# A change to a kernel

A Trainium2 kernel in raw Bass. Each change is traced through the code before it is run; then its result is given, and at the end why.

## The inputs

From the reference program:

~~~python
D_MODEL = 1024
BATCH = 1
SEQ = 512
DEPTH = 2
CHUNK = 64
Q_BLOCK = 128
N_EVEN = (DEPTH + 1) // 2
N_ODD = DEPTH // 2
CONV_WIDTH = D_MODEL // 2
CONV_KERNEL = 31
RWKV_WIDTH = D_MODEL // 2
RWKV_HEAD = 64
RWKV_HEADS = RWKV_WIDTH // RWKV_HEAD
DECAY_LORA = 64
AAA_LORA = 64
GATE_LORA = 160
RWKV_IN = 3 * RWKV_WIDTH + DECAY_LORA + AAA_LORA + GATE_LORA
EVEN_IN = 2 * CONV_WIDTH + RWKV_IN
DIFF_HEADS = 8
DIFF_HEAD_DIM = 64
DIFF_V_DIM = 2 * DIFF_HEAD_DIM
DIFF_WIDTH = DIFF_HEADS * DIFF_V_DIM
ROPE_DIM = DIFF_HEAD_DIM // 4
ROPE_THETA = 500000.0
PEER_HEADS = 8
PEER_KEYS = 128
PEER_EXPERTS = PEER_KEYS * PEER_KEYS
PEER_QDIM = 256
PEER_HALF = PEER_QDIM // 2
PEER_TOPK = 16
PEER_TOKEN_BLOCK = 128
NORM_EPS = 1e-6
LN_EPS = 1e-5
RWKV_GN_EPS = 64e-5
kernel_name = "hybrid_conv_rwkv7_diffattn_peer_trunk"
~~~

The reference program's inputs, by name, type and shape:

~~~text
x: float32 [1, 512, 1024]
c: float32 [1, 1024]
positions: int32 [1, 512]
ada_w: float32 [2, 1024, 6144]
ada_b: float32 [2, 6144]
norm_mix_g: float32 [2, 1024]
norm_ffn_g: float32 [2, 1024]
hyb_w_in: float32 [1, 1024, 2848]
conv_w: float32 [1, 31, 512]
conv_b: float32 [1, 512]
conv_ln_g: float32 [1, 512]
conv_ln_b: float32 [1, 512]
rwkv_mu: float32 [1, 1824]
rwkv_w0: float32 [1, 512]
rwkv_w2: float32 [1, 64, 512]
rwkv_a0: float32 [1, 512]
rwkv_a2: float32 [1, 64, 512]
rwkv_g2: float32 [1, 160, 512]
rwkv_k_k: float32 [1, 512]
rwkv_k_a: float32 [1, 512]
rwkv_r_k: float32 [1, 8, 64]
rwkv_ln_g: float32 [1, 512]
rwkv_ln_b: float32 [1, 512]
hyb_w_out: float32 [1, 1024, 1024]
diff_w_qkv: float32 [1, 1024, 3072]
diff_lq1: float32 [1, 64]
diff_lk1: float32 [1, 64]
diff_lq2: float32 [1, 64]
diff_lk2: float32 [1, 64]
diff_subln_g: float32 [1, 128]
diff_w_out: float32 [1, 1024, 1024]
peer_w_q: float32 [2, 1024, 2048]
peer_subkeys: float32 [2, 2, 128, 128]
peer_u: float32 [2, 16384, 1024]
peer_v: float32 [2, 16384, 1024]
final_g: float32 [1024]
~~~

## The kernel

This version passes the check below. Parts that the changes do not touch are left out, as marked.

~~~python
import math
from contextlib import ExitStack
import numpy as np
import concourse.bass as bass
from concourse import mybir
F32 = mybir.dt.float32
I32 = mybir.dt.int32
U32 = mybir.dt.uint32
ALU = mybir.AluOpType
ACT = mybir.ActivationFunctionType
AX = mybir.AxisListType
P = 128
D = 1024
S = 512
KD = D // P
TB = S // P
COLS = 512
RING = 2
PAGE = 2048
PAGES = 14
TILES = 4
CONV_K = 31
EVEN_IN = 2848
HEAD = 64
CH = 64
NC = S // CH
DIFF_HEADS = 8
HALF_ROPE = 8
ROPE_THETA = 500000.0
KEYS = 128
TOPK = 16
PEER_HEADS = 8
SLOTS = PEER_HEADS * TOPK
EXPERTS = KEYS * KEYS
GROUP = 8
# ... lines 36 to 39 left out
class Core:
    def __init__(self, nc, stack, A):
        self.nc, self.stack, self.A = nc, stack, A
        self.open_sems = []
        self.turns_sp, self.turns_pe, self.turns_act, self.turns_dve, self.turns_pool = (
            stack.enter_context(nc.semaphore("turns_" + n)) for n in ("sp", "pe", "act", "dve", "pool"))
        self.x = self.sb("x_res", [P, TB, D])
        self.h = self.sb("h_tok", [P, TB, D])
        self.hT = self.sb("h_chan", [P, KD, S])
        self.mod = self.sb("mod_rows", [P, 6, D])
        self.gain = self.sb("gain_row", [P, D])
        self.pages = self.sb("pages", [P, PAGES, PAGE])
        self.ident = self.sb("ident", [P, P])
        self.small = self.sb("small", [P, 64])
        self.cond = self.sb("cond", [P, KD, P])
        self.rows = self.sb("c_rows", [P, 1, P])
        self.psum = stack.enter_context(nc.psum_tensor("banks", [P, 8, COLS], F32))
    def sb(self, name, shape, dtype=F32):
        return self.stack.enter_context(self.nc.sbuf_tensor(name, shape, dtype))
    def sem(self, name):
        self.open_sems.append(self.nc.alloc_semaphore(name))
        return self.open_sems[-1]
# ... lines 62 to 64 left out
            def _(pool):
                self.nc.clear_and_free_semaphores(self.open_sems)
        self.open_sems = []
    def page(self, first, count=1):
        return self.pages[:, first:first + count, :].rearrange("p a b -> p (a b)")
# ... lines 70 to 73 left out
def over(ap, shape, axis):
    return ap.unsqueeze(axis).broadcast_to(shape)
def row(vec):
    return vec.unsqueeze(0).broadcast_to([P, vec.shape[0]])
def setup(core, stream):
    nc, A = core.nc, core.A
    c_loaded, ident_steps = core.sem("c_loaded"), core.sem("ident_steps")
    core.x_loaded = core.sem("x_loaded")
    x_loaded = core.x_loaded
    with nc.Block() as block:
        @block.sync
        def _(sp):
            sp.dma_start(core.rows[0:KD, 0, :], A["c"].rearrange("a (k p) -> (a k) p", p=P)).then_inc(c_loaded, 16)
            stream.start(sp)
            sp.dma_start(core.mod[:, :, :].rearrange("p a b -> p (a b)"), row(A["ada_b"][0])).then_inc(x_loaded, 16)
            sp.dma_start(core.x[:, :, :], A["x"][0].rearrange("(b p) d -> p b d", p=P)).then_inc(x_loaded, 16)
            sp.wait_ge(c_loaded, 16)
        @block.gpsimd
        def _(pool):
            pool.memset(core.ident[:, :], 0.0).then_inc(ident_steps, 1)
            pool.wait_ge(ident_steps, 1)
            pool.affine_select(out=core.ident[:, :], in_=core.ident[:, :], compare_op=ALU.not_equal, fill=1.0,
                               base=0, pattern=[[-1, P]], channel_multiplier=1).then_inc(ident_steps, 1)
            pool.wait_ge(ident_steps, 2)
def columns(core, name, cols, rows, blocks):
    nc = core.nc
    loaded, cleared, turned = core.sem(name + "_loaded"), core.sem(name + "_cleared"), core.sem(name + "_turned")
    count = sum(len(b) for b in blocks)
    with nc.Block() as block:
        @block.vector
        def _(dve):
            dve.memset(rows[:, :, :], 0.0).then_inc(cleared, 1)
            dve.wait_ge(turned, len(blocks))
            for b in range(len(blocks)):
                dve.tensor_copy(cols[:, b, :], core.psum[:, b, 0:P])
        @block.sync
        def _(sp):
            sp.wait_ge(cleared, 1)
            for b, parts in enumerate(blocks):
                for first, src in parts:
                    sp.dma_start(rows[first:first + src.shape[0], b, 0:src.shape[1]], src).then_inc(loaded, 16)
        @block.tensor
        def _(pe):
            pe.wait_ge(loaded, 16 * count)
# ... lines 118 to 127 stand in the diff
    def start(self, sp):
        for s in range(RING):
            self.load(sp, s, s, COLS)
def weight_stream(core, stream, product, evacuate, engine="vector", first_wait=None):
    name = stream.name
    chunk_done, half_free = core.sem(name + "_chunk_done"), core.sem(name + "_half_free")
    reader_turns = core.turns_dve if engine == "vector" else core.turns_act
    n_cols = stream.w.shape[2]
    pairs = n_cols // COLS // RING
    rest = [(c, min(COLS, n_cols - c * COLS)) for c in range(pairs * RING, (n_cols + COLS - 1) // COLS)]
    with core.nc.Block() as block:
        @block.sync
        def _(sp):
            def load(c, s, width):
                sp.wait_ge(chunk_done, c + 1)
                sp.sem_inc(core.turns_sp, 1)
                stream.load(sp, c, s, width)
            if pairs > 1:
                with sp.Fori(1, pairs) as i:
                    for s in range(RING):
                        load(i * RING + s, s, COLS)
            for c, width in rest:
                load(c, c % RING, width)
        @block.tensor
        def _(pe):
            pe.sem_inc(chunk_done, RING)
            def multiply(c, i, s, width):
                pe.wait_ge(stream.loaded[s], (i + 1) * 16)
                pe.wait_ge(half_free, c + 1)
                product(pe, s, width).then_inc(chunk_done, 1)
# ... lines 158 to 162 left out
        def reader(e):
            e.sem_inc(half_free, RING)
            if first_wait is not None:
                e.wait_ge(first_wait[0], first_wait[1])
            def read(c, s, width):
                e.wait_ge(chunk_done, c + RING + 1)
# ... lines 169 to 189 left out
def channel_products(core, rhs):
# ... lines 191 to 206 left out
def first_adaln(core, stream):
    silu_done, turned = core.sem("c_silu_done"), core.sem("c_turned")
    column = core.small[:, 0:KD]
    with core.nc.Block() as block:
        @block.tensor
        def _(pe):
            pe.transpose(core.psum[:, 0, 0:KD], core.rows[0:KD, 0, :], core.ident[0:KD, 0:KD]).then_inc(turned, 1)
        @block.scalar
        def _(act):
            act.wait_ge(turned, 1)
            act.activation(column, core.psum[:, 0, 0:KD], ACT.Silu).then_inc(silu_done, 1)
        @block.vector
        def _(dve):
            dve.wait_ge(silu_done, 1)
            dve.tensor_copy(core.cond[:, :, :], over(column, [P, KD, P], 2))
    mod = core.mod[:, :, :].rearrange("p a b -> p (a b)")
    def evacuate(dve, c, s, width):
        cols = bass.ds(c * COLS, COLS)
        dve.tensor_tensor(mod[:, cols], core.psum[:, TB * s, :], mod[:, cols], ALU.add)
    weight_stream(core, stream, adaln_products(core, stream), evacuate, first_wait=(core.x_loaded, 32))
def norm(core, name, g, shift=None, scale=None, stream=None, late=None):
    nc = core.nc
    g_loaded, squares, var_ready, root, block_done, turned, late_done = (
        core.sem(f"{name}_{n}") for n in
# ... lines 231 to 234 left out
    with nc.Block() as block:
        @block.sync
        def _(sp):
            sp.dma_start(core.gain[:, :], row(g)).then_inc(g_loaded, 16)
            if late is not None:
                sp.dma_start(late[0], late[1]).then_inc(late_done, 16)
            if stream is not None:
                stream.start(sp)
            if late is not None:
                sp.wait_ge(late_done, 16)
# ... lines 245 to 285 left out
        def _(pe):
            for k in range(KD):
                for b in range(TB):
                    last = pe.transpose(core.psum[:, k, b * P:(b + 1) * P], core.h[:, b, k * P:(k + 1) * P],
                                        core.ident[:, :])
                last.then_inc(turned, 1)
        @block.vector
        def _(dve):
            for k in range(0, KD, 2):
                dve.wait_ge(turned, k + 1)
                dve.tensor_copy(core.hT[:, k, :], core.psum[:, k, :])
        @block.scalar
        def _(act):
            for k in range(1, KD, 2):
                act.wait_ge(turned, k + 1)
                act.copy(core.hT[:, k, :], core.psum[:, k, :])
def residual(core, stream, gate):
    tmp = core.page(4).rearrange("p (a b) -> p a b", a=TB)
    def evacuate(dve, c, s, width):
        cols = bass.ds(c * COLS, COLS)
        for b in range(TB):
            dve.tensor_tensor(tmp[:, b, :], core.psum[:, TB * s + b, :], gate[:, cols], ALU.mult)
        dve.drain()
        for b in range(TB):
            dve.tensor_tensor(core.x[:, b, cols], core.x[:, b, cols], tmp[:, b, :], ALU.add)
    weight_stream(core, stream, token_products(core, core.hT), evacuate)
Z_VALUE, Z_GATE, Z_R, Z_K, Z_V, Z_LOW = range(4, 10)
MU_ROWS = 15
VECTORS = ["rwkv_w0", "rwkv_a0", "rwkv_k_k", "rwkv_k_a", "rwkv_r_k", "rwkv_ln_g", "rwkv_ln_b",
           "conv_b", "conv_ln_g", "conv_ln_b"]
def even_in(core, stream):
    z = core.page(4, 6).rearrange("p (a b) -> p a b", b=S)
    def evacuate(act, c, s, width):
        for j in range((width + P - 1) // P):
            m = min(P, width - j * P)
            act.copy(z[0:m, bass.ds(c * TILES + j, 1), :].squeeze(1), core.psum[0:m, TB * s + j, :])
    weight_stream(core, stream, channel_products(core, core.hT), evacuate, engine="scalar")
def even_parameters(core, own):
    nc, A = core.nc, core.A
    cols = own.enter_context(nc.sbuf_tensor("even_cols", [P, 2, P], F32))
    rows = core.page(0).rearrange("p (a b) -> p a b", b=P)[:, 0:2, :]
    mu = A["rwkv_mu"][0]
    full = (MU_ROWS - 1) * P
    parts = [(0, mu[0:full].rearrange("(a b) -> a b", b=P)), (MU_ROWS - 1, mu[full:].unsqueeze(0))]
# ... lines 330 to 335 left out
    def par(name, tile):
        at = tile if name == "mu" else MU_ROWS + VECTORS.index(name) * TILES + tile
# ... lines 338 to 341 left out
def conv_module(core, par, tap, later):
# ... lines 343 to 353 left out
    ring = core.page(10, 4).rearrange("p (s k n) -> p s k n", s=RING, k=KD)
# ... lines 355 to 361 left out
    chunk_done, row_ready = core.sem("later_chunk_done"), core.sem("later_row_ready")
    with nc.Block() as block, ExitStack() as rows:
# ... lines 364 to 366 left out
        def _(sp):
            def load(c, s):
                cols = bass.ds(c * COLS, COLS)
                sp.dma_start(ring[:, s, :, :], ada_w[:, :, cols]).then_inc(w_loaded[s], 16)
                sp.dma_start(bias[0:1, s, :], ada_b[:, cols]).then_inc(b_loaded[s], 16)
# ... lines 372 to 390 left out
        def _(pool):
            pool.memset(one_row, 1.0)
            pool.memset(ones, 1.0 / COLS)
            pool.memset(u[:, :, 0:PAD], 0.0)
            pool.drain().then_inc(ones_set, 1)
        @block.scalar
        def _(act):
# ... lines 398 to 411 left out
            for t in range(TILES):
                act.wait_ge(normed, t + 1)
                act.activation(core.hT[:, t, :], acc[:, t, :], ACT.Silu, bias=par("conv_ln_b", t),
                               scale=par("conv_ln_g", t))
# ... lines 416 to 471 left out
    nc, A = core.nc, core.A
# ... lines 473 to 483 left out
    loaded, ones_set, mixed, low_act, w_sum, a_sum, g_sum, w_read, a_read = (
        core.sem("f_" + n) for n in
        ("loaded", "ones_set", "mixed", "low_act", "w_sum", "a_sum", "g_sum", "w_read", "a_read"))
    kk_sq, ss_sum, ss_read, root, cum_done, exps, rk_ready, rk_sum, kk_done, exp_read = (
        core.sem("f_" + n) for n in
        ("kk_sq", "ss_sum", "ss_read", "root", "cum_done", "exps", "rk_ready", "rk_sum", "kk_done", "exp_read"))
# ... lines 490 to 493 left out
        def _(sp):
            for dst, src in ((w2, A["rwkv_w2"][0]), (a2, A["rwkv_a2"][0]), (g2, A["rwkv_g2"][0][0:P, :]),
                             (g2b, A["rwkv_g2"][0][P:, :])):
                sp.dma_start(dst, src).then_inc(loaded, 16)
# ... lines 498 to 647 left out
        def _(pool):
            for n in range(2):
                half = slice(n * CH, (n + 1) * CH)
                pool.iota(bits[half, 0, :], [[0, CH]], base=0, channel_multiplier=1)
                pool.iota(bits[half, 1, :], [[1, CH]], base=0, channel_multiplier=0)
                pool.drain()
            pool.drain().then_inc(iotas, 1)
# ... lines 655 to 705 left out
def rwkv_inverse(core, level):
# ... lines 707 to 711 left out
    PER_BANK = COLS // CH
    GROUPS = TILES
    x_copied, masked, z_done, z_read, x_done, x_read = (
        core.sem("inv_" + n) for n in ("x_copied", "masked", "z_done", "z_read", "x_done", "x_read"))
    wide = "p (n t) -> p n t"
# ... lines 717 to 719 left out
        return dve.tensor_tensor(group(mT, g).rearrange(wide, t=CH), group(mabT, g).rearrange(wide, t=CH),
                                 at_level.broadcast_to([P, PER_BANK, CH]), ALU.mult)
# ... lines 722 to 802 left out
    state_ready, rhs_done, rhs_read, u_done, u_read, s_done, y_done, y_read = (
        core.sem("s_" + n) for n in
        ("state_ready", "rhs_done", "rhs_read", "u_done", "u_read", "s_done", "y_done", "y_read"))
# ... lines 806 to 849 left out
        def _(act):
            for c in range(NC):
                act.wait_ge(y_done, c + 1)
                act.copy(y[:, c, :, :], ps(4 + c % 2)).then_inc(y_read, 1)
# ... lines 854 to 892 left out
        def _(act):
            act.wait_ge(var_ready, 1)
            act.activation(stat[:, 1, :], stat[:, 1, :], ACT.Sqrt).then_inc(root, 1)
# ... lines 896 to 909 left out
        par, tap = even_parameters(core, own)
# ... lines 911 to 927 left out
    def evacuate(act, c, s, width):
        for b in range(TB):
            act.copy(qkv[:, b, bass.ds(c * COLS, COLS)], core.psum[:, TB * s + b, :])
    weight_stream(core, stream, token_products(core, core.hT), evacuate, engine="scalar")
def rotary(core):
    nc, A = core.nc, core.A
# ... lines 934 to 941 left out
    heads = qkv_view(core)[:, :, 0:2 * D].rearrange("p b (m f) -> p b m f", f=HEAD)
    part = [core.page(1)[:, k * maps * HALF_ROPE:(k + 1) * maps * HALF_ROPE]
            .rearrange("p (m f) -> p m f", f=HALF_ROPE) for k in range(4)]
    loaded, angles, sines = core.sem("rope_loaded"), core.sem("rope_angles"), core.sem("rope_sines")
    steps = np.arange(0, 2 * HALF_ROPE, 2, dtype=np.float32) / np.float32(2 * HALF_ROPE)
    freqs = np.float32(1.0) / np.power(np.float32(ROPE_THETA), steps)
    with nc.Block() as block:
        @block.sync
        def _(sp):
            with nc.allow_non_contiguous_dma("one position for each partition"):
                sp.dma_start(pos_i, A["positions"][0].rearrange("(b p) -> p b", p=P)).then_inc(loaded, 16)
        @block.vector
        def _(dve):
# ... lines 955 to 980 left out
            for b in range(TB):
                first, second = heads[:, b, :, 0:HALF_ROPE], heads[:, b, :, HALF_ROPE:2 * HALF_ROPE]
# ... lines 983 to 991 left out
        def _(act):
            act.wait_ge(angles, 1)
            act.activation(sin, sin, ACT.Sin)
            act.activation(cos, cos, ACT.Sin)
            act.drain().then_inc(sines, 1)
def turn_qk(core):
# ... lines 998 to 1000 left out
    turned, even_read, odd_read = core.sem("qk_turned"), core.sem("qk_even_read"), core.sem("qk_odd_read")
# ... lines 1002 to 1013 left out
        def _(dve):
            for t in range(0, tiles, 2):
                dve.wait_ge(turned, t + 1)
                dve.tensor_copy(qk[:, t, :], core.psum[:, t % 8, :]).then_inc(even_read, 1)
        @block.scalar
        def _(act):
            for t in range(1, tiles, 2):
                act.wait_ge(turned, t + 1)
                act.copy(qk[:, t, :], core.psum[:, t % 8, :]).then_inc(odd_read, 1)
def differential(core, lambda_init):
    nc, A = core.nc, core.A
# ... lines 1025 to 1041 left out
    scale = HEAD ** -0.5
    with nc.Block() as block:
        @block.sync
        def _(sp):
            for n, name in enumerate(("diff_lq1", "diff_lk1", "diff_lq2", "diff_lk2")):
                sp.dma_start(lam_rows[:, n, :], row(A[name][0])).then_inc(lam_loaded, 16)
# ... lines 1048 to 1062 left out
        def _(pe):
            def scores(head, i):
                n, j, keys = head * TB + i, i % 2, (i + 1) * P
# ... lines 1066 to 1110 left out
        def _(act):
            act.wait_ge(dots, 1)
            act.activation(dot, dot, ACT.Exp).then_inc(lam_exps, 1)
            act.sem_inc(scores_free, 2)
            act.sem_inc(turned_read, 2)
            def exps(head, i):
                n, j, keys = head * TB + i, i % 2, (i + 1) * P
                act.wait_ge(max_ready, n + 1)
                act.sem_inc(core.turns_act, 1)
# ... lines 1120 to 1123 left out
                act.sem_inc(scores_free, 1)
            def copy_turned(head, i):
                n, j = head * TB + i, i % 2
                act.wait_ge(turned, n + 3)
                act.sem_inc(core.turns_act, 1)
                act.wait_ge(out_done, n + 1)
                act.sem_inc(core.turns_act, 1)
# ... lines 1131 to 1142 left out
        def _(dve):
# ... lines 1144 to 1149 left out
            dve.drain().then_inc(dots, 1)
# ... lines 1151 to 1158 left out
            def maxima(head, i):
                n, j, keys = head * TB + i, i % 2, (i + 1) * P
# ... lines 1161 to 1166 left out
            def combine(head, i):
                n, j, keys = head * TB + i, i % 2, (i + 1) * P
# ... lines 1169 to 1180 left out
            def take_out(head, i):
# ... lines 1182 to 1184 left out
                dve.tensor_copy(core.h[:, i, bass.ds(head * P, P)], core.psum[:, 6 + j, 0:P]).then_inc(out_free, 1)
# ... lines 1186 to 1198 left out
def sub_norm(core, lambda_init, stream):
    nc, A = core.nc, core.A
# ... lines 1201 to 1205 left out
    g_loaded, var_ready, root = core.sem("sub_g_loaded"), core.sem("sub_var_ready"), core.sem("sub_root")
    with nc.Block() as block:
        @block.sync
        def _(sp):
            sp.dma_start(g, row(A["diff_subln_g"][0])).then_inc(g_loaded, 16)
            stream.start(sp)
        @block.vector
        def _(dve):
# ... lines 1214 to 1222 left out
            dve.tensor_scalar(g, g, 1.0 - lambda_init, None, ALU.mult)
            dve.drain()
            dve.tensor_tensor(o, o, over(stat, [P, groups, P], 2), ALU.mult)
            dve.drain()
            dve.tensor_tensor(o, o, over(g, [P, groups, P], 1), ALU.mult)
        @block.scalar
        def _(act):
            act.wait_ge(var_ready, 1)
            act.activation(stat, stat, ACT.Sqrt).then_inc(root, 1)
def odd_mixer(core, l, w_qkv):
    lambda_init = 0.8 - 0.6 * math.exp(-0.3 * l)
    w_out = Stream(core, "w_out1", core.A["diff_w_out"][0])
    qkv_products(core, w_qkv)
    rotary(core)
    turn_qk(core)
    differential(core, lambda_init)
    sub_norm(core, lambda_init, w_out)
    turn(core, "attention_out")
    residual(core, w_out, core.mod[:, 2, :])
# ... lines 1242 to 1285 stand in the diff
    dve.drain()
    for r in range(len(rows)):
        dve.max_index(index[r][:, 0:8], best[r][:, 0:8], rows[r])
        dve.match_replace(work[r], best[r][:, 0:8], rows[r], LEAST)
    dve.drain()
    for r in range(len(rows)):
        dve.max(best[r][:, 8:16], work[r])
    dve.drain()
# ... lines 1294 to 1332 stand in the diff
            else:
                dve.tensor_scalar(digit, top_at, TOPK - 1, None, ALU.bitwise_and)
# ... lines 1335 to 1488 stand in the diff
                bank = 2 * (b % 2)
                if b >= 2:
                    pe.wait_ge(y_read, b - 1)
# ... lines 1492 to 1502 stand in the diff
                        last.then_inc(v_used, 1)
                for half in range(2):
                    last = pe.matmul(core.psum[:, bank + half, :], zeros, core.h[:, 0, half * COLS:(half + 1) * COLS],
# ... lines 1506 to 1515 stand in the diff
        core.later = nc.dram_tensor("adaln_row1", (1, 6 * D), F32, kind="Internal").ap()
        ada0 = Stream(core, "ada0", A["ada_w"][0])
        setup(core, ada0)
        first_adaln(core, ada0)
        w_in = Stream(core, "w_in", A["hyb_w_in"][0])
        norm(core, "norm_mix0", A["norm_mix_g"][0], core.mod[:, 0, :], core.mod[:, 1, :], w_in)
        even_mixer(core, w_in)
        core.retire()
        mod = core.mod[:, :, :].rearrange("p a b -> p (a b)")
        later = core.later.broadcast_to([P, 6 * D])
        peer(core, 0, (mod[:, 0:5 * D], later[:, 0:5 * D]))
        core.retire()
        w_qkv = Stream(core, "qkv", A["diff_w_qkv"][0])
        norm(core, "norm_mix1", A["norm_mix_g"][1], core.mod[:, 0, :], core.mod[:, 1, :], w_qkv,
             late=(mod[:, 5 * D:], later[:, 5 * D:]))
        odd_mixer(core, 1, w_qkv)
        core.retire()
        peer(core, 1)
        core.retire()
        norm(core, "final", A["final_g"])
        stored = core.sem("stored")
        with nc.Block() as block:
            @block.sync
            def _(sp):
                sp.dma_start(out[0].rearrange("(b p) d -> p b d", p=P), core.h[:, :, :]).then_inc(stored, 16)
                sp.wait_ge(stored, 16)
# ... lines 1542 to 1546 left out
def kernel(**inputs):
# ... lines 1548 to 1550 left out
    arrays, A = {}, {}
    for name in _INS:
        a = np.ascontiguousarray(inputs[name])
        arrays[f"in_{name}"] = a
        A[name] = nc.dram_tensor(f"in_{name}", a.shape, mybir.dt.from_np(a.dtype), kind="ExternalInput").ap()
# ... lines 1556 to 1559 left out
~~~

## The check

Each version is built for the chip and then run in the instruction-level simulator with its race detector on. The run must end, and the outputs must be finite and agree with the reference within bounds. A version can fail by a data race, a semaphore race, a deadlock, NaN or inf, wrong values, a read of memory that it has not written, or a refusal by the build. The simulator fills memory that was never written with NaN and refuses most reads of bytes that still belong to an earlier tile.

## Change 1, to the kernel above

~~~diff
--- before.py
+++ after.py
@@ -118,10 +118,10 @@
             for b in range(len(blocks)):
                 pe.transpose(core.psum[:, b, 0:P], rows[:, b, :], core.ident[:, :]).then_inc(turned, 1)
 class Stream:
-    def __init__(self, core, name, w):
+    def __init__(self, core, name, w, first_page=0):
         self.core, self.name = core, name
         self.w = w.rearrange("(k p) n -> p k n", p=P)
-        self.ring = core.page(0, 4).rearrange("p (s k n) -> p s k n", s=RING, k=KD)
+        self.ring = core.page(first_page, 4).rearrange("p (s k n) -> p s k n", s=RING, k=KD)
         self.loaded = [core.sem(f"{name}_w_loaded{s}") for s in range(RING)]
     def load(self, sp, c, s, width):
         sp.dma_start(self.ring[:, s, :, 0:width], self.w[:, :, bass.ds(c * COLS, width)]).then_inc(self.loaded[s], 16)
@@ -1242,44 +1242,18 @@
 SIDES = 2 * PEER_HEADS
 LEAST = -3.0e38
 QUARTERS = 4
+QUARTER_SIDES = SIDES // QUARTERS
+QUARTER_SLOTS = SLOTS // QUARTERS
+QUARTER_GROUPS = QUARTER_SLOTS // GROUP
+LAG = 2
 def peer_views(core):
-    sel = core.page(12)[:, 0:2 * TB * SLOTS].rearrange("p (a b s) -> p a b s", a=2, b=TB)
-    return sel[:, 0, :, :].bitcast(U32), sel[:, 1, :, :]
-def peer_scores(core, l, stream):
-    nc, A = core.nc, core.A
-    name = f"peer{l}"
-    qT = core.page(4, 4).rearrange("p (a t) -> p a t", t=S)
-    def evacuate(act, c, s, width):
-        for j in range(TILES):
-            act.copy(qT[:, bass.ds(c * TILES + j, 1), :].squeeze(1), core.psum[:, TB * s + j, :])
-    weight_stream(core, stream, channel_products(core, core.hT), evacuate, engine="scalar")
-    keysT = core.page(1)[:, 0:2 * KEYS].rearrange("p (a b) -> p a b", a=2)
-    rows = core.page(0)[:, 0:2 * KEYS].rearrange("p (a b) -> p a b", a=2)
-    columns(core, name + "_keys", keysT, rows, [[(0, A["peer_subkeys"][l][side])] for side in range(2)])
-    scores = core.page(8, 4).rearrange("p (b n k) -> p b n k", b=TB, n=SIDES)
-    done, even_read, odd_read = (core.sem(f"{name}_{n}") for n in ("scored", "even_read", "odd_read"))
-    with nc.Block() as block:
-        @block.tensor
-        def _(pe):
-            for n in range(SIDES):
-                if n >= 8:
-                    pe.wait_ge((even_read, odd_read)[n % 2], (n - 8) // 2 + 1)
-                for b in range(TB):
-                    last = pe.matmul(core.psum[:, n % 8, b * P:(b + 1) * P], qT[:, n, b * P:(b + 1) * P],
-                                     keysT[:, n % 2, :], start=True, stop=True)
-                last.then_inc(done, 1)
-        @block.vector
-        def _(dve):
-            for n in range(0, SIDES, 2):
-                dve.wait_ge(done, n + 1)
-                dve.tensor_copy(scores[:, :, n, :], core.psum[:, n % 8, :].rearrange("p (b k) -> p b k", b=TB))\
-                   .then_inc(even_read, 1)
-        @block.scalar
-        def _(act):
-            for n in range(1, SIDES, 2):
-                act.wait_ge(done, n + 1)
-                act.copy(scores[:, :, n, :], core.psum[:, n % 8, :].rearrange("p (b k) -> p b k", b=TB))\
-                   .then_inc(odd_read, 1)
+    sel = core.page(12)[:, 0:2 * TB * SLOTS].rearrange("p (a n) -> p a n", a=2)
+    return sel[:, 0, :].bitcast(U32), sel[:, 1, :]
+def peer_keys(core, l):
+    keysT = core.page(13)[:, PAGE - 2 * KEYS:].rearrange("p (a b) -> p a b", a=2)
+    rows = core.page(13)[:, 0:2 * KEYS].rearrange("p (a b) -> p a b", a=2)
+    columns(core, f"peer{l}_keys", keysT, rows, [[(0, core.A["peer_subkeys"][l][side])] for side in range(2)])
+    return keysT
 def top16(dve, rows, work, best, index):
     for r in range(len(rows)):
         dve.max(best[r][:, 0:8], rows[r])
@@ -1294,39 +1268,37 @@
     for r in range(len(rows)):
         dve.max_index(index[r][:, 8:16], best[r][:, 8:16], work[r])
     dve.drain()
-def selection(core, l, dve, ready, exps):
+def selection(core, l, dve, selected):
     scores = core.page(8, 4).rearrange("p (b n k) -> p b (n k)", b=TB, n=SIDES)
     experts, gates = peer_views(core)
-    wide = core.hT[:, :, :].rearrange("p a b -> p (a b)")
-    cand, work = wide[:, 0:PAGE], wide[:, PAGE:2 * PAGE]
+    rows, heads, slots = QUARTER_SIDES, QUARTER_SIDES // 2, QUARTER_SLOTS
+    small = core.page(13)[:, 0:COLS]
+    cand, work = core.page(13)[:, COLS:2 * COLS], core.page(13)[:, 2 * COLS:3 * COLS]
     hot = work.rearrange("p (s i) -> p s i", i=TOPK)
-    parts = [core.page(13)[:, n * 256:(n + 1) * 256] for n in range(8)]
-    best, where = parts[0], parts[1].bitcast(U32)
-    wheref = parts[2]
-    top, top_at = parts[3][:, 0:SLOTS], parts[3][:, SLOTS:].bitcast(U32)
-    digit, digitf = parts[4][:, 0:SLOTS].bitcast(U32), parts[4][:, SLOTS:]
-    chosen = [parts[5][:, 0:SLOTS], parts[5][:, SLOTS:]]
-    iota16 = parts[6][:, 0:TOPK]
-    total = parts[7][:, 0:PEER_HEADS]
-    def rows_of(page, count):
-        return [page.rearrange("p (r k) -> p r k", r=count)[:, r, :] for r in range(count)]
+    best, where, wheref = small[:, 0:64], small[:, 64:128].bitcast(U32), small[:, 128:192]
+    top, top_at = small[:, 192:224], small[:, 224:256].bitcast(U32)
+    digit, digitf = small[:, 256:288].bitcast(U32), small[:, 288:320]
+    chosen = [small[:, 320:352], small[:, 352:384]]
+    iota16, total = small[:, 384:400], small[:, 400:400 + heads]
+    def rows_of(ap, count):
+        return [ap.rearrange("p (r k) -> p r k", r=count)[:, r, :] for r in range(count)]
     def by_head(ap):
-        return ap.rearrange("p (h s) -> p h s", h=PEER_HEADS)
-    def best_keys(b):
-        top16(dve, rows_of(scores[:, b, :], SIDES), rows_of(work, SIDES), rows_of(best, SIDES), rows_of(where, SIDES))
-        sides = best.rearrange("p (h m i) -> p h m i", h=PEER_HEADS, m=2)
-        dve.tensor_tensor(cand.rearrange("p (h i j) -> p h i j", h=PEER_HEADS, i=TOPK),
-                          over(sides[:, :, 0, :], [P, PEER_HEADS, TOPK, TOPK], 3),
-                          over(sides[:, :, 1, :], [P, PEER_HEADS, TOPK, TOPK], 2), ALU.add)
+        return ap.rearrange("p (h s) -> p h s", h=heads)
+    def choose(k):
+        b, quarter = k // QUARTERS, k % QUARTERS
+        own = slice(k * slots, (k + 1) * slots)
+        scored = scores[:, b, quarter * COLS:(quarter + 1) * COLS]
+        top16(dve, rows_of(scored, rows), rows_of(work, rows), rows_of(best, rows), rows_of(where, rows))
+        sides = best.rearrange("p (h m i) -> p h m i", h=heads, m=2)
+        dve.tensor_tensor(cand.rearrange("p (h i j) -> p h i j", h=heads, i=TOPK),
+                          over(sides[:, :, 0, :], [P, heads, TOPK, TOPK], 3),
+                          over(sides[:, :, 1, :], [P, heads, TOPK, TOPK], 2), ALU.add)
         dve.tensor_copy(wheref, where)
         dve.drain()
-    def best_pairs(b):
-        top16(dve, rows_of(cand, PEER_HEADS), rows_of(work, PEER_HEADS), rows_of(top, PEER_HEADS),
-              rows_of(top_at, PEER_HEADS))
-        dve.tensor_tensor(by_head(gates[:, b, :]), by_head(top),
-                          by_head(top)[:, :, 0:1].broadcast_to([P, PEER_HEADS, TOPK]), ALU.subtract)
-    def expert_numbers(b):
-        keys = wheref.rearrange("p (h m i) -> p h m i", h=PEER_HEADS, m=2)
+        top16(dve, rows_of(cand, heads), rows_of(work, heads), rows_of(top, heads), rows_of(top_at, heads))
+        dve.tensor_tensor(by_head(gates[:, own]), by_head(top),
+                          by_head(top)[:, :, 0:1].broadcast_to([P, heads, TOPK]), ALU.subtract)
+        keys = wheref.rearrange("p (h m i) -> p h m i", h=heads, m=2)
         for m in range(2):
             if m == 0:
                 dve.tensor_scalar(digit, top_at, 4, None, ALU.logical_shift_right)
@@ -1335,154 +1307,203 @@
             dve.drain()
             dve.tensor_copy(digitf, digit)
             dve.drain()
-            dve.tensor_tensor(hot, over(digitf, [P, SLOTS, TOPK], 2), over(iota16, [P, SLOTS, TOPK], 1),
+            dve.tensor_tensor(hot, over(digitf, [P, slots, TOPK], 2), over(iota16, [P, slots, TOPK], 1),
                               ALU.is_equal)
             dve.drain()
-            hot4 = hot.rearrange("p (h s) i -> p h s i", h=PEER_HEADS)
-            dve.tensor_tensor(hot4, hot4, over(keys[:, :, m, :], [P, PEER_HEADS, TOPK, TOPK], 2), ALU.mult)
+            hot4 = hot.rearrange("p (h s) i -> p h s i", h=heads)
+            dve.tensor_tensor(hot4, hot4, over(keys[:, :, m, :], [P, heads, TOPK, TOPK], 2), ALU.mult)
             dve.drain()
             dve.tensor_reduce(chosen[m], hot, AX.X, ALU.add)
             dve.drain()
         dve.scalar_tensor_tensor(chosen[0], chosen[0], float(KEYS), chosen[1], ALU.mult, ALU.add)
         dve.drain()
-        dve.tensor_scalar(experts[:, b, :], chosen[0], float(l * EXPERTS), None, ALU.add)
-        dve.drain().then_inc(ready, 1)
-    def normalise(b):
-        dve.wait_ge(exps, b + 1)
-        dve.tensor_reduce(total, by_head(gates[:, b, :]), AX.X, ALU.add)
+        dve.tensor_scalar(experts[:, own], chosen[0], float(l * EXPERTS), None, ALU.add)
+        dve.drain().then_inc(selected, QUARTER_GROUPS)
+    def normalise(k):
+        own = slice(k * slots, (k + 1) * slots)
+        dve.tensor_reduce(total, by_head(gates[:, own]), AX.X, ALU.add)
         dve.drain()
         dve.reciprocal(total, total)
         dve.drain()
-        dve.tensor_tensor(by_head(gates[:, b, :]), by_head(gates[:, b, :]), over(total, [P, PEER_HEADS, TOPK], 2),
-                          ALU.mult)
+        dve.tensor_tensor(by_head(gates[:, own]), by_head(gates[:, own]), over(total, [P, heads, TOPK], 2), ALU.mult)
         dve.drain()
-    return (best_keys, best_pairs, expert_numbers), normalise, iota16
-def peer_mix(core, l, late):
+    return choose, normalise, iota16
+def peer_mix(core, l, stream, keysT, late):
     nc, A = core.nc, core.A
     name = f"peer{l}_mix"
     experts, gates = peer_views(core)
+    scores = core.page(8, 4).rearrange("p (b n k) -> p b n k", b=TB, n=SIDES)
+    qT = scores[:, :, SIDES - TILES:, :].rearrange("p b n k -> p b (n k)")
     u_rows = core.page(0, 4).rearrange("p (s d) -> p s d", d=D)
     v_rows = core.page(4, 4).rearrange("p (s d) -> p s d", d=D)
     work = core.gain
     u_at = work[:, 0:2 * GROUP].bitcast(U32).rearrange("p (q s) -> p q s", q=2)
     v_at = work[:, 16:16 + 2 * GROUP].bitcast(U32).rearrange("p (q s) -> p q s", q=2)
-    dot_group = work[:, 32:32 + 2 * GROUP].rearrange("p (q s) -> p q s", q=2)
+    dot_group = work[:, 32:32 + GROUP]
+    iota_i = work[:, 48:48 + TOPK].bitcast(I32)
+    weight = work[:, 64:64 + 2 * QUARTER_SLOTS].rearrange("p (q s) -> p q s", q=2)
     zeros = work[:, 128:128 + P]
-    dots = work[:, 256:256 + 2 * SLOTS].rearrange("p (q s) -> p q s", q=2)
-    weight = work[:, 512:512 + 2 * SLOTS].rearrange("p (q s) -> p q s", q=2)
+    dots = work[:, 512:512 + TB * SLOTS]
     diag = core.page(12)[:, 2 * TB * SLOTS:].rearrange("p (s t) -> p s t", s=GROUP)
-    iota_i = work[:, 768:768 + TOPK].bitcast(I32)
     gate2 = core.mod[:, 5, :].rearrange("p (a b) -> p a b", a=2)
-    GROUPS = SLOTS // GROUP
+    ALL, BLOCK_GROUPS = TB * QUARTERS, SLOTS // GROUP
+    LAG_GROUPS = LAG * QUARTER_GROUPS
     u_loaded = [core.sem(f"{name}_u_loaded{s}") for s in range(GROUP)]
     v_loaded = [core.sem(f"{name}_v_loaded{s}") for s in range(GROUP)]
-    (u_free, v_used, at_staged, zero_set, iota_set, selected, exps, diag_ready, dots_ready, gelu_ready, weight_ready, y_done, y_read) = (core.sem(f"{name}_{n}") for n in (
-         "u_free", "v_used", "at_staged", "zero_set", "iota_set", "selected", "exps", "diag_ready", "dots_ready", "gelu_ready", "weight_ready",
-         "y_done", "y_read"))
+    (q_done, q_read, scored, scores_ready, scores_free,
+     u_free, v_used, at_staged, zero_set, iota_set, selected, diag_ready, dots_ready, gelu_ready, weight_ready,
+     y_done, y_read, late_done) = (core.sem(f"{name}_{n}") for n in (
+         "q_done", "q_read", "scored", "scores_ready", "scores_free",
+         "u_free", "v_used", "at_staged", "zero_set", "iota_set", "selected", "diag_ready", "dots_ready",
+         "gelu_ready", "weight_ready", "y_done", "y_read", "late_done"))
     u_tab = A["peer_u"].rearrange("l e d -> (l e) d")
     v_tab = A["peer_v"].rearrange("l e d -> (l e) d")
-    steps = [(b if b < TB else None, b - 1 if b else None) for b in range(TB + 1)]
-    late_done = core.sem(name + "_late_done")
     with nc.Block() as block:
-        if late is not None:
-            @block.sync
-            def _(sp):
+        @block.sync
+        def _(sp):
+            for c in range(RING, QUARTERS):
+                sp.wait_ge(q_done, (c - RING + 1) * TILES)
+                stream.load(sp, c, c % RING, COLS)
+            if late is not None:
                 sp.dma_start(late[0], late[1]).then_inc(late_done, 16)
                 sp.wait_ge(late_done, 16)
         @block.gpsimd
         def _(pool):
             pool.iota(iota_i, [[1, TOPK]], base=0, channel_multiplier=0).then_inc(iota_set, 1)
             pool.memset(zeros, 0.0).then_inc(zero_set, 1)
-            staged = 0
-            for u_block, v_block in steps:
-                if u_block is not None:
-                    pool.wait_ge(selected, u_block + 1)
-                both = (u_block is not None) + (v_block is not None)
-                with pool.Fori(0, GROUPS // 2) as i:
-                    for q in range(2):
-                        group = i * 2 + q
-                        cols = bass.ds(group * GROUP, GROUP)
-                        if u_block is not None:
-                            pool.tensor_copy(u_at[:, q, :], experts[:, u_block, cols]).then_inc(at_staged, 1)
-                        if v_block is not None:
-                            pool.tensor_copy(v_at[:, q, :], experts[:, v_block, cols]).then_inc(at_staged, 1)
-                        pool.wait_ge(at_staged, (group + 1) * both + staged)
+            def gather(group, s, at, rows, table, free, loaded):
+                pool.wait_ge(free, group * GROUP + (s + 1))
+                pool.sem_inc(core.turns_pool, 1)
+                pool.indirect_dma_start(rows[:, s, :], None, table,
+                                        bass.IndirectOffsetOnAxis(ap=at[:, s:s + 1], axis=0)).then_inc(loaded[s], 16)
+            def rounds(pair, u_lead, with_v, staged):
+                both = (u_lead is not None) + with_v
+                for q in range(2):
+                    group = pair * 2 + q
+                    if u_lead is not None:
+                        u_group = pair * 2 + (q + u_lead)
+                        pool.wait_ge(selected, u_group + 1)
                         pool.sem_inc(core.turns_pool, 1)
-                        for s in range(GROUP):
-                            if u_block is not None:
-                                pool.wait_ge(u_free, group * GROUP + (u_block * SLOTS + s + 1))
-                                pool.sem_inc(core.turns_pool, 1)
-                                pool.indirect_dma_start(
-                                    u_rows[:, s, :], None, u_tab,
-                                    bass.IndirectOffsetOnAxis(ap=u_at[:, q, s:s + 1], axis=0)).then_inc(u_loaded[s], 16)
-                            if v_block is not None:
-                                pool.wait_ge(v_used, group * GROUP + (v_block * SLOTS + s + 1))
-                                pool.sem_inc(core.turns_pool, 1)
-                                pool.indirect_dma_start(
-                                    v_rows[:, s, :], None, v_tab,
-                                    bass.IndirectOffsetOnAxis(ap=v_at[:, q, s:s + 1], axis=0)).then_inc(v_loaded[s], 16)
-                staged += both * GROUPS
+                        pool.tensor_copy(u_at[:, q, :], experts[:, bass.ds(u_group * GROUP, GROUP)]).then_inc(at_staged, 1)
+                    if with_v:
+                        pool.tensor_copy(v_at[:, q, :], experts[:, bass.ds(group * GROUP, GROUP)]).then_inc(at_staged, 1)
+                    pool.wait_ge(at_staged, group * both + (both + staged))
+                    pool.sem_inc(core.turns_pool, 1)
+                    for s in range(GROUP):
+                        if u_lead is not None:
+                            gather(u_group, s, u_at[:, q, :], u_rows, u_tab, u_free, u_loaded)
+                        if with_v:
+                            gather(group, s, v_at[:, q, :], v_rows, v_tab, v_used, v_loaded)
+            lag, last = LAG_GROUPS // 2, TB * BLOCK_GROUPS // 2
+            with pool.Fori(0, lag) as pair:
+                rounds(pair, 0, False, 0)
+            with pool.Fori(0, last - lag) as pair:
+                rounds(pair, LAG_GROUPS, True, LAG_GROUPS)
+            with pool.Fori(last - lag, last) as pair:
+                rounds(pair, None, True, TB * BLOCK_GROUPS)
         @block.vector
         def _(dve):
-            pieces, normalise, iota16 = selection(core, l, dve, selected, exps)
+            choose, normalise, iota16 = selection(core, l, dve, selected)
+            def u_dots(k, first, last):
+                with dve.Fori(k * QUARTER_GROUPS + first, k * QUARTER_GROUPS + last) as group:
+                    for s in range(GROUP):
+                        dve.wait_ge(u_loaded[s], group * 16 + 16)
+                        dve.tensor_tensor_reduce(
+                            out=u_rows[:, s, :], in0=u_rows[:, s, :], in1=core.h[:, k // QUARTERS, :], scale=1.0,
+                            scalar=0.0, op0=ALU.mult, op1=ALU.add,
+                            accum_out=dot_group[:, s:s + 1]).then_inc(u_free, 1)
+                    dve.drain()
+                    dve.tensor_copy(dots[:, bass.ds(group * GROUP, GROUP)], dot_group)
+                    dve.drain()
+            def weigh(k):
+                own = slice(k * QUARTER_SLOTS, (k + 1) * QUARTER_SLOTS)
+                dve.wait_ge(gelu_ready, k + 1)
+                normalise(k)
+                dve.tensor_tensor(weight[:, k % 2, :], dots[:, own], gates[:, own], ALU.mult).then_inc(weight_ready, 1)
+            def add_block(b):
+                dve.wait_ge(y_done, b + 1)
+                y = core.psum[:, 2 * (b % 2):2 * (b % 2) + 2, :]
+                dve.tensor_tensor(y, y, gate2, ALU.mult)
+                dve.drain()
+                xb = core.x[:, b, :].rearrange("p (a b) -> p a b", a=2)
+                dve.tensor_tensor(xb, xb, y, ALU.add).then_inc(y_read, 1)
+                dve.drain()
             dve.sem_inc(u_free, GROUP)
             dve.wait_ge(iota_set, 1)
             dve.tensor_copy(iota16, iota_i)
-            for piece in pieces:
-                piece(0)
-            for u_block, v_block in steps:
-                for quarter in range(QUARTERS if u_block is not None else 0):
-                    par = u_block % 2
-                    with dve.Fori(quarter * GROUPS // QUARTERS // 2, (quarter + 1) * GROUPS // QUARTERS // 2) as i:
-                        for q in range(2):
-                            group = i * 2 + q
-                            for s in range(GROUP):
-                                dve.wait_ge(u_loaded[s], group * 16 + (u_block * GROUPS + 1) * 16)
-                                dve.tensor_tensor_reduce(
-                                    out=u_rows[:, s, :], in0=u_rows[:, s, :], in1=core.h[:, u_block, :], scale=1.0,
-                                    scalar=0.0, op0=ALU.mult, op1=ALU.add,
-                                    accum_out=dot_group[:, q, s:s + 1]).then_inc(u_free, 1)
-                            dve.drain()
-                            dve.tensor_copy(dots[:, par, bass.ds(group * GROUP, GROUP)], dot_group[:, q, :])
-                    if quarter < len(pieces) and u_block + 1 < TB:
-                        pieces[quarter](u_block + 1)
-                if u_block is not None:
-                    dve.drain().then_inc(dots_ready, 1)
-                    normalise(u_block)
-                    dve.wait_ge(gelu_ready, u_block + 1)
-                    dve.tensor_tensor(weight[:, par, :], dots[:, par, :], gates[:, u_block, :], ALU.mult)\
-                       .then_inc(weight_ready, 1)
-                if v_block is not None:
-                    dve.wait_ge(y_done, v_block + 1)
-                    y = core.psum[:, 2 * (v_block % 2):2 * (v_block % 2) + 2, :]
-                    dve.tensor_tensor(y, y, gate2, ALU.mult)
-                    dve.drain()
-                    xb = core.x[:, v_block, :].rearrange("p (a b) -> p a b", a=2)
-                    dve.tensor_tensor(xb, xb, y, ALU.add).then_inc(y_read, 1)
-                    dve.drain()
+            dve.wait_ge(scores_ready, 1)
+            choose(0)
+            for k in range(ALL):
+                u_dots(k, 0, QUARTER_GROUPS // 2)
+                if k:
+                    weigh(k - 1)
+                if k + 1 < ALL:
+                    if k + 1 < QUARTERS:
+                        dve.wait_ge(scores_ready, k + 2)
+                    choose(k + 1)
+                if k > QUARTERS and (k - LAG) % QUARTERS == 0:
+                    add_block((k - LAG) // QUARTERS - 1)
+                u_dots(k, QUARTER_GROUPS // 2, QUARTER_GROUPS)
+                dve.drain().then_inc(dots_ready, 1)
+            weigh(ALL - 1)
+            add_block(TB - 1)
         @block.scalar
         def _(act):
-            def exp_gates(b):
-                act.wait_ge(selected, b + 1)
-                act.activation(gates[:, b, :], gates[:, b, :], ACT.Exp).then_inc(exps, 1)
-            exp_gates(0)
-            for u_block, v_block in steps:
-                if v_block is not None:
-                    act.wait_ge(weight_ready, v_block + 1)
-                    with act.Fori(0, GROUPS) as group:
-                        for s in range(GROUP):
-                            act.wait_ge(v_used, group * GROUP + (v_block * SLOTS + s + 1))
-                            act.sem_inc(core.turns_act, 1)
-                            act.activation(diag[:, s, :], core.ident[:, :], ACT.Copy,
-                                           scale=weight[:, v_block % 2, bass.ds(group * GROUP + s, 1)])\
-                               .then_inc(diag_ready, 1)
-                if u_block is not None and u_block + 1 < TB:
-                    exp_gates(u_block + 1)
-                if u_block is not None:
-                    act.wait_ge(dots_ready, u_block + 1)
-                    act.activation(dots[:, u_block % 2, :], dots[:, u_block % 2, :], ACT.Gelu).then_inc(gelu_ready, 1)
+            act.sem_inc(q_read, TILES)
+            act.sem_inc(scores_free, 1)
+            with act.Fori(0, QUARTERS) as c:
+                for j in range(TILES):
+                    act.wait_ge(q_done, c * TILES + j + 1)
+                    act.sem_inc(core.turns_act, 1)
+                    act.copy(qT[:, j, :], core.psum[:, j, :]).then_inc(q_read, 1)
+                act.wait_ge(scored, c + 1)
+                act.sem_inc(core.turns_act, 1)
+                for j in range(TILES):
+                    act.copy(scores[:, :, bass.ds(c * TILES + j, 1), :].squeeze(2),
+                             core.psum[:, 4 + j, :].rearrange("p (b k) -> p b k", b=TB))
+                act.drain().then_inc(scores_ready, 1)
+                act.sem_inc(scores_free, 1)
+            def diagonals(k):
+                act.wait_ge(weight_ready, k + 1)
+                with act.Fori(0, QUARTER_GROUPS) as group:
+                    for s in range(GROUP):
+                        act.wait_ge(v_used, group * GROUP + (k * QUARTER_SLOTS + s + 1))
+                        act.sem_inc(core.turns_act, 1)
+                        act.activation(diag[:, s, :], core.ident[:, :], ACT.Copy,
+                                       scale=weight[:, k % 2, bass.ds(group * GROUP + s, 1)]).then_inc(diag_ready, 1)
+            for k in range(ALL):
+                own = slice(k * QUARTER_SLOTS, (k + 1) * QUARTER_SLOTS)
+                act.wait_ge(dots_ready, k + 1)
+                act.activation(gates[:, own], gates[:, own], ACT.Exp)
+                act.activation(dots[:, own], dots[:, own], ACT.Gelu)
+                act.drain().then_inc(gelu_ready, 1)
+                if k:
+                    diagonals(k - 1)
+            diagonals(ALL - 1)
         @block.tensor
         def _(pe):
+            with pe.Fori(0, QUARTERS // RING) as i:
+                for s in range(RING):
+                    c = i * RING + s
+                    pe.wait_ge(stream.loaded[s], i * 16 + 16)
+                    pe.sem_inc(core.turns_pe, 1)
+                    for j in range(TILES):
+                        pe.wait_ge(q_read, c * TILES + (j + 1))
+                        pe.sem_inc(core.turns_pe, 1)
+                        for d in range(KD):
+                            last = pe.matmul(core.psum[:, j, :], stream.ring[:, s, d, j * P:(j + 1) * P],
+                                             core.hT[:, d, :], start=(d == 0), stop=(d == KD - 1))
+                        last.then_inc(q_done, 1)
+                    pe.wait_ge(scores_free, c + 1)
+                    pe.sem_inc(core.turns_pe, 1)
+                    for j in range(TILES):
+                        pe.wait_ge(q_read, c * TILES + (j + 1 + TILES))
+                        pe.sem_inc(core.turns_pe, 1)
+                        for b in range(TB):
+                            last = pe.matmul(core.psum[:, 4 + j, b * P:(b + 1) * P], qT[:, j, b * P:(b + 1) * P],
+                                             keysT[:, j % 2, :], start=True, stop=True)
+                    last.then_inc(scored, 1)
+            pe.wait_ge(scores_free, QUARTERS + 1)
             pe.sem_inc(v_used, GROUP)
             pe.wait_ge(zero_set, 1)
             for b in range(TB):
@@ -1492,11 +1513,11 @@
                 for half in range(2):
                     pe.matmul(core.psum[:, bank + half, :], zeros, core.h[:, 0, half * COLS:(half + 1) * COLS],
                               start=True, stop=False)
-                with pe.Fori(0, GROUPS) as group:
+                with pe.Fori(b * BLOCK_GROUPS, (b + 1) * BLOCK_GROUPS) as group:
                     for s in range(GROUP):
-                        pe.wait_ge(v_loaded[s], group * 16 + (b * GROUPS + 1) * 16)
+                        pe.wait_ge(v_loaded[s], group * 16 + 16)
                         pe.sem_inc(core.turns_pe, 1)
-                        pe.wait_ge(diag_ready, group * GROUP + (b * SLOTS + s + 1))
+                        pe.wait_ge(diag_ready, group * GROUP + (s + 1))
                         for half in range(2):
                             last = pe.matmul(core.psum[:, bank + half, :], diag[:, s, :],
                                              v_rows[:, s, half * COLS:(half + 1) * COLS], start=False, stop=False)
@@ -1506,10 +1527,9 @@
                                      start=False, stop=True)
                 last.then_inc(y_done, 1)
 def peer(core, l, late=None):
-    w_q = Stream(core, f"peer{l}_q", core.A["peer_w_q"][l])
+    w_q = Stream(core, f"peer{l}_q", core.A["peer_w_q"][l], first_page=4)
     norm(core, f"norm_ffn{l}", core.A["norm_ffn_g"][l], core.mod[:, 3, :], core.mod[:, 4, :], w_q)
-    peer_scores(core, l, w_q)
-    peer_mix(core, l, late)
+    peer_mix(core, l, w_q, peer_keys(core, l), late)
 def trunk(nc, A, out):
     with ExitStack() as stack:
         core = Core(nc, stack, A)
~~~

### Trace

1. Hunks in order.
- `Stream` gains `first_page`; the peer q ring moves to pages 4..7, the bytes of `v_rows`.
- `peer_scores` goes. `peer_keys` puts keysT at page 13 [1792:2048] and rows at [0:256]. `experts` and `gates` become flat, 512 each.
- `selection` works per quarter: `small` is page 13 [0:512], `cand` [512:1024], `work` [1024:1536]. `selected` rises by 4 per quarter. `exps` goes.
- `peer_mix` takes in the q and score matmuls (banks 0..3 and 4..7). qT aliases `scores` sides 12..15. New semaphores: q_done, q_read, scored, scores_ready, scores_free.
- Pool, DVE and ACT loops are rewritten with a lag of 8 groups; PE group numbers become global.

2. Layouts. Page 13: small, cand and work end at 1536, below keysT at 1792. `rows` overlaps small, but `columns` is an earlier block. In `gain`: u_at 0:16, v_at 16:32, dot_group 32:40, iota 48:64, weight 64:128, zeros 128:256, dots 512:1024, all disjoint. cand is 2·16·16=512, hot 32·16=512, best 4·16=64. The shapes agree.

3. Weight ring. `norm` starts chunks 0 and 1. SP loads c=2 after `q_done>=4` and c=3 after `q_done>=8`, which are the readers of slots 0 and 1. PE waits `loaded[s]>=i*16+16`, so 16 then 32. Each semaphore has one DMA in flight. Can a v gather overwrite the ring early? It waits `v_used>=1`, which PE first raises after `pe.wait_ge(scores_free, QUARTERS + 1)`. The value 5 needs ACT's c=3 trip, which waited on `q_done>=16`, the completion of the last ring matmul. The ring is safe.

4. q_read starts at 4, and copy (c,j) brings it to 4c+j+5. The q matmul (c,j) waits 4c+j+1, the copy (c-1,j), so bank j is free. The score matmul waits 4c+j+5, its own qT. Can copy (c+1,j) overwrite qT under score matmuls of c? ACT issues it after `act.wait_ge(scored, c + 1)`, and `scored` is attached to the last matmul. The Trainium skill, PSUM — Partial Sum Buffer, states that matmuls complete in program order. Ordered.

5. qT alias. qT[:, j, :] is block j, sides 12..15. At c=3 the score copies overwrite it after `scored>=4`, when all readers are done. DVE reads quarter 3 only after `scores_ready>=4`; choose(0..2) read sides 0..11, apart from qT. Score matmuls use `start=True, stop=True` on disjoint columns, so nothing accumulates. Banks 4..7 are reused after `scores_free>=c+1`. That is a bare `sem_inc`, but it follows `act.drain().then_inc(scores_ready, 1)`, and the same page says a drain waits for the engine to go idle. The y banks 0..3 are first written after `scores_free>=5`.

6. Pool counts. Loop 1, pairs 0..3, both=1: waits group+1, giving 1..8. Loop 2, pairs 0..27, both=2, staged=8: group 0 waits 10 (8+2); group 55 waits 120; u_group runs 8..63. Loop 3, groups 56..63, both=1, staged=64: group 56 waits 121, group 63 waits 128. Each value equals the number of copies issued. `selected>=u_group+1` is first met at 4(k+1) for quarter k, and the total is 64. u gathers wait `u_free>=8g+s+1`, with an initial 8, which is the dot of group g-1, slot s. The v side matches through v_used.

7. Is u_at[:, q] restaged while a group g-2 gather still reads it? Before staging g, Pool issued the gathers of g-1, which waited for the dots of g-2; those dots waited on `u_loaded`. For v_at, `v_used` implies PE waited on `v_loaded` of g-2. At loop seams q stays group%2, since 8 and 56 are even. Closed by the `free` wait.

8. Deadlock? Pool round G handles u group G+8 and v group G. DVE's first half of trip k needs u groups up to 4k+1, so rounds up to 4k-7. The v gather there needs PE on group 4k-8, so diagonals(k-2). ACT issues that after gelu(k-1), which needs `dots_ready>=k`, given at the end of trip k-1. The second half needs u group 4k+3, round 4k-5, PE group 4k-6, still quarter k-2, and weigh(k-2) ran in trip k-1. On PE's side, a diag of group g waits only on group g-1. No cycle here.

9. `add_block`: k>4 and (k-2)%4==0 gives k=6, 10, 14, blocks 0, 1, 2, and block 3 after the loop. At k=6, y_done(0) needs PE groups to 15, so diagonals(3), issued after gelu(4). It also needs v round 15, paired with u group 23. That group needs `selected>=24`, from choose(5) in trip 4. It needs u_free from group 22, done in trip 5. All precede. PE block 2 waits `y_read>=1` (k=6) and block 3 waits `y_read>=2` (k=10). Block 2's v groups pair with u groups 40 and up, needed from trip 10. At k=10 the first half needs u group 41, round 33, PE group 32, which needs only `y_read>=1`. At k=14 the first half needs groups to 57, round 49, PE group 48, `y_read>=2`, already given.

10. Gates. ACT's Exp waits `dots_ready>=k+1`, a DVE drain after choose(k). normalise(k) follows `gelu_ready>=k+1`, an ACT drain. This replaces the removed `exps` wait. In choose, the gates write and the later `dve.drain()` calls keep their former spacing. `dot_group` is now single, with a drain on both sides of its copy.

11. `weight` has two slots. weigh(k) writes slot k%2, and diagonals(k-2) reads the same slot as its `scale`. Is the write ordered after those reads? weigh(k) waits `gelu_ready>=k+1`. ACT order is gelu(k-1), diagonals(k-2), gelu(k), `act.drain().then_inc(gelu_ready, 1)`. The drain covers diagonals(k-2). The final weigh(15) is covered likewise: gelu(15) follows diagonals(13). Closed by that drain.

12. First instructions. `dve.tensor_copy(iota16, iota_i)` is read only after top16's drains. The late DMA writes mod[0:5D]; gate2 is row 5. `hT` no longer holds cand and work, so the q matmuls read it intact. Side n=4c+j has parity j%2, matching keysT. SP's loads end before PE finishes, since PE waits on them.

13. Semaphores and build. `weight_stream`'s two and three scoring semaphores go and five come, so the count does not grow. `scores_free` is raised only from ACT's sequencer, and PE waits 1..5 in step. q_read's initial 4 comes before any copy; q matmul (0,j) waits 1..4. The register-indexed ACT write `bass.ds(c * TILES + j, 1)` goes to SBUF fp32, and ACT reads PSUM, both legal. Sums such as `c * TILES + j + 1` need registers in ACT's loop; the Trainium skill does not say what limit applies.

14. Weighing. No step found an unordered access, a wrong count or a cycle. The riskiest new accesses are the v gathers onto the ring pages, closed by `pe.wait_ge(scores_free, QUARTERS + 1)` ahead of `pe.sem_inc(v_used, GROUP)`, and the qT alias, closed by `act.wait_ge(scored, c + 1)`. The remaining risk lies in the bare sequencer increments and in builder limits. The forecast is a pass.

Verdict before the run: it passes the check (chance of passing: 70 in 100).

### Result

The version passed the check.

## Why change 1 passed

A near version failed with a data race:

~~~text
RaceCondition: Single-core race (core 0)
WRITE(pages) without proper synchronization with prior op READ(pages) which is PE instruction #2415, but this WRITE is only synchronized with PE instructions through #2409. The current op is SDMA packets on HWDGE queue of SP (qSPDynamicHW) engines 0,1,2,3,4,5,6,7,8,9,10,11,12,13,14,15 (#82 on engine 0).
Prior Instruction I-8127 :  PE Matmult out=[dt.float32@banks_set:[[4096, 128], [1, 512]]] in=[dt.float32@h_chan_set+2560:[[4096, 128], [1, 512]], dt.float32@pages_set+10752:[[28672, 128], [1, 128]]] start_tensor_calc=False stop_tensor_calc=False tile_size=(128, 128) tile_position=(0, 0) 
[cut]
~~~

From that version to this one:

~~~diff
--- before.py
+++ after.py
@@ -1351,8 +1351,8 @@
     u_loaded = [core.sem(f"{name}_u_loaded{s}") for s in range(GROUP)]
     v_loaded = [core.sem(f"{name}_v_loaded{s}") for s in range(GROUP)]
-    (q_done, q_read, chunk_done, scored, scores_ready, scores_free,
+    (q_done, q_read, scored, scores_ready, scores_free,
      u_free, v_used, at_staged, zero_set, iota_set, selected, diag_ready, dots_ready, gelu_ready, weight_ready,
      y_done, y_read, late_done) = (core.sem(f"{name}_{n}") for n in (
-         "q_done", "q_read", "chunk_done", "scored", "scores_ready", "scores_free",
+         "q_done", "q_read", "scored", "scores_ready", "scores_free",
          "u_free", "v_used", "at_staged", "zero_set", "iota_set", "selected", "diag_ready", "dots_ready",
          "gelu_ready", "weight_ready", "y_done", "y_read", "late_done"))
@@ -1363,5 +1363,5 @@
         def _(sp):
             for c in range(RING, QUARTERS):
-                sp.wait_ge(chunk_done, c - RING + 1)
+                sp.wait_ge(q_done, (c - RING + 1) * TILES)
                 stream.load(sp, c, c % RING, COLS)
             if late is not None:
@@ -1495,5 +1495,4 @@
                                              core.hT[:, d, :], start=(d == 0), stop=(d == KD - 1))
                         last.then_inc(q_done, 1)
-                    pe.sem_inc(chunk_done, 1)
                     pe.wait_ge(scores_free, c + 1)
                     pe.sem_inc(core.turns_pe, 1)
~~~

The easiest place to break is the refill of the two-slot weight ring, now in pages 4 to 7. SP overwrites slot `c % RING` with chunk 2 or 3 while the q matmuls of chunk 0 or 1 may still be reading it.

The line that keeps it right is `sp.wait_ge(q_done, (c - RING + 1) * TILES)`, which waits for 4, then 8. `q_done` is raised by `last.then_inc(q_done, 1)` on the matmul itself.

The rule comes from the Trainium skill, PSUM — Partial Sum Buffer. An increment attached to the producing instruction fires on completion, and matmuls complete in program order. A bare increment that the sequencer executes, with no drain and no wait that covers the matmul before it, only follows dispatch.

The near version waited on `chunk_done`, raised by a bare `pe.sem_inc(chunk_done, 1)`. Its message shows an SP-queue DMA writing `pages` synchronized only through PE #2409, while #2415 still reads `pages`. That matmul reads `h_chan_set+2560`, which is d=5, and `pages_set+10752`, which is 8192 + 5·512: slot 0, j=0. The write is therefore likely the load of chunk 2.

The passing version keeps bare increments, such as `act.sem_inc(scores_free, 1)` and `pe.sem_inc(v_used, GROUP)`. The first, where it stands inside ACT's loop, follows `act.drain()`. The second follows the wait for `scores_free` to reach 5, which traces back to `q_done` reaching 16. A chip run is not run.

The trace in hindsight. Step 3 decided it: the refills wait for `q_done` at 4 and 8. It did not state that the increment's attachment to the matmul makes that wait sound, and step 14 ranked other accesses as riskier.

Step 13 left `exps` out of its count: two semaphores from `weight_stream`, three scoring semaphores and `exps` go, six against five new. The count falls by one, so "the count does not grow" holds.

The result settles step 13's doubt about register sums in ACT's loop, since the build accepted them. It settles step 14's doubt about bare increments in the simulator only.

To carry over. When a DMA refills a ring slot that matmuls read, check that the semaphore it waits on is not raised by a bare `sem_inc` placed after the matmuls with no wait or drain between that covers them; `then_inc` on the last reading matmul, on a later matmul or on a drain is sound. Then recount the wait value per slot.
